# A change to a kernel

A Trainium2 kernel in raw Bass. Each change is traced through the code before it is run; then its result is given, and at the end why.

## The inputs

From the reference program:

~~~python
D_MODEL = 1024
BATCH = 1
SEQ = 512
DEPTH = 2
HEAD_DIM = 64
GROUP_HEADS = 4
GROUP_WIDTH = GROUP_HEADS * HEAD_DIM
N_GROUPS = 4
MIX_WIDTH = N_GROUPS * GROUP_WIDTH
BLOCK = 128
NEG_INF = -1e30
FOX_H = GROUP_HEADS
FOX_BIAS_INIT = 3.0
MLA_H = GROUP_HEADS
MLA_Q_RANK = D_MODEL // 4
MLA_KV_RANK = D_MODEL // 8
MLA_NOPE = HEAD_DIM
MLA_ROPE = HEAD_DIM // 2
MLA_V = HEAD_DIM
ROPE_THETA = 10000.0
SB_H = GROUP_HEADS
SWA_H = GROUP_HEADS
SWA_KV_H = 2
WINDOW = 128
D_FF = ((8 * D_MODEL + 767) // 768) * 256
ALPHA = (2.0 * DEPTH) ** 0.25
BETA = (8.0 * DEPTH) ** -0.25
SPLIT_SIZES = (
    FOX_H * HEAD_DIM, FOX_H * HEAD_DIM, FOX_H * HEAD_DIM, FOX_H,
    MLA_Q_RANK, MLA_KV_RANK, MLA_ROPE,
    SB_H * HEAD_DIM, SB_H * HEAD_DIM, SB_H * HEAD_DIM,
    SWA_H * HEAD_DIM, SWA_KV_H * HEAD_DIM, SWA_KV_H * HEAD_DIM,
)
IN_WIDTH = sum(SPLIT_SIZES)
MIX_WIDTH_2 = D_MODEL
DA_WIDTH = MIX_WIDTH_2 // 2
SC_WIDTH = MIX_WIDTH_2 // 4
DA_HEAD_DIM = 64
Q_BLOCK = 128
def setup_inputs(seed=0):
    out = dict(first_inputs(seed))
    for name, value in second_inputs(seed + 1).items():
        if name != "x":
            out[name + "_2"] = value
    return out
def setup_inputs(seed=0):
    import zlib
    import numpy as np
    out = dict(_drawn_inputs(seed))
    spreads = {}
    factors = {'fox_b_f': 26.392,
     'mla_g_q': 8.0,
     'mla_g_kv': 4.183,
     'swa_sinks': 3.68,
     'mix_g': 2.832,
     'ffn1_norm_2': 4.28,
     'lam_k1_2': 5.857,
     'lam_k2_2': 8.0,
     'subln_gain_2': 20.45,
     'lru_conv_b_2': 13.626,
     'lru_ba_2': 170.939,
     'lru_bx_2': 64.0,
     'ffn2_norm_2': 6.345,
     'final_norm_2': 21.102,
     'mix_norm_2': 3.077,
     'lru_wa_2': 3.109}
    for name, (base, spread) in spreads.items():
        noise = np.random.default_rng([zlib.crc32(name.encode()), seed]).standard_normal(out[name].shape)
        drawn = base * np.exp(spread * noise) if base else spread * noise
        out[name] = __import__('jax').numpy.asarray(drawn.astype(out[name].dtype))
    for name, factor in factors.items():
        out[name] = (out[name] * factor).astype(out[name].dtype)
    return out
~~~

## The kernel

This version passes the check below. Parts that the changes do not touch are left out, as marked.

~~~python
from contextlib import ExitStack, contextmanager
import math
import numpy as np
import concourse.bass as bass
from concourse import mybir
F32 = mybir.dt.float32
F32R = mybir.dt.float32r
ALU = mybir.AluOpType
ACT = mybir.ActivationFunctionType
AX = mybir.AxisListType
P = 128
D = 1024
S = 512
DEPTH = 2
HD = 64
DC = D // P
TT = S // P
FF = 2816
FC = FF // P
# ... lines 20 to 23 left out
SLOTS = 4
UNIT = 8 * P
# ... lines 26 to 31 left out
C1 = dict(mix_g=0, ln1_g=8, ln1_b=16, ln2_g=24, ln2_b=32, g_q=40, g_kv=42, b_f=43, sink=44)
N1 = 48
C2 = dict(ffn1=0, mix=8, ffn2=16, sc_w=24, lru_w=30, lru_b=38, ba=40, bx=42, lam=44, subln=46,
# ... lines 35 to 38 left out
HALF = S // 2
KEPT = DC // 2 * P
PLAIN = 4
PAIRED = (FC - PLAIN) // 2
FFN_STARTS = dict(ffn=[B1_UNITS * l + B1_PROJ + DC for l in range(DEPTH)],
                  ffn1=[DEPTH * B1_UNITS + B2_UNITS * l for l in range(DEPTH)],
                  ffn2=[DEPTH * B1_UNITS + B2_UNITS * l + FFN_UNITS + B2_PROJ + DC for l in range(DEPTH)])
GATE_UNITS = {}
# ... lines 47 to 53 stand in the diff
def raw_count(n):
    return 16 * (n // SLOTS + 1)
GROUPS = ("fox", "mla", "stick", "swa")
T5W = 3 * P
HALVES = (slice(0, S // 2), slice(S // 2, S))
LN_HALVED = dict(ln1=DC - 2, ln2=DC - 1)
LN_LAG = 3
FIRST_EARLY = 5
LN_STARTS = dict(ln1=((0, 0), (1, 0), (2, 0), (0, 1), (1, 1), (2, 1), (0, 2), (1, 2), (2, 2), (3, 0), (3, 1), (3, 2),
                      (0, 3), (1, 3), (2, 3), (3, 3), "stats", (0, 4), (1, 4), (2, 4), (3, 4), "factors",
                      (0, 5), (1, 5), (2, 5), (3, 5), (0, 6), (1, 6), (2, 6), (3, 6), (0, 7), (1, 7), (2, 7), (3, 7)),
                 ln2=((0, 0), (1, 0), (0, 1), (1, 1), (0, 2), (1, 2), "stats", (2, 0), (2, 1), (2, 2), (0, 3), (1, 3), (2, 3),
                      (0, 4), (1, 4), (2, 4), (3, 0), (3, 1), "factors", (0, 5), (1, 5), (2, 5), (3, 2), (3, 3), (0, 6), (1, 6),
                      (2, 6), (3, 4), (3, 5), (0, 7), (1, 7), (2, 7), (3, 6), (3, 7)))
LN_SOURCE = dict(ln1=("wo",), ln2=("ffn", "down"))
def ln_parts(tag):
    first = LN_HALVED[tag]
# ... lines 71 to 107 left out
    return next((key for key, _, end in DIFF_FILLERS if end == n), None)
# ... lines 109 to 126 left out
    return next((key for key, _, end in FILLERS if end == n), None)
def group_at(n, behind):
    g, at = divmod(n - GROUP_ITEMS - behind, GROUP_ITEMS)
    return GROUPS[g] if at == 0 and 0 <= g < len(GROUPS) - 1 else None
def t5_parts(bank):
    out = []
    for m in range(8):
        lo, hi = max(m * T5W, bank * S), min((m + 1) * T5W, (bank + 1) * S)
# ... lines 135 to 150 left out
        kept, self.lap = self.lap, (layer, l)
# ... lines 152 to 186 left out
    def done(self, key, n=1):
        key = self.here(key)
        assert key not in self.events, (self.name, key)
        self.total += n
        self.events[key] = [self.total, {}]
        self.open[-1].append(key)
        self.counts.found[self.name] = self.events
        return self.sem, n
# ... lines 195 to 203 left out
    def after(self, key, rounds=None):
        return self.sem, self.number(key, rounds)
# ... lines 206 to 218 left out
def build(nc, t, known):
    counts = Counts(known)
    loop = counts.loop
    with ExitStack() as ctx:
# ... lines 223 to 232 left out
        resid = sb("resid", [P, DC, S])
        raw = sb("raw", [P, SLOTS, UNIT])
        w_hi = sb("w_hi", [P, SLOTS, UNIT], F32R)
        w_sum, = overlay(("w_sum", [P, SLOTS, UNIT], F32))
        w_lo = sb("w_lo", [P, SLOTS, UNIT], F32R)
# ... lines 238 to 250 left out
        shift_weights, _, ln_sum, ln_squares, ln_square = overlay(
            ("shift_weights", [P, P], F32R), ("ahead_of_sums", [P, S - P], F32), ("ln_sum", [P, S], F32), ("ln_squares", [P, S], F32),
            ("ln_square", [P, 2, S], F32))
        _, shift_source = overlay(("ahead_of_squares", [P, 2 * S], F32), ("shift_source", [P, S], F32R))
        tails, = overlay(("tails", [P, 4, S], F32))
        _, parts = overlay(("ahead_of_parts", [P, S], F32), ("parts", [P, 4, HALF], F32))
        _, t5_lo = overlay(("factor_kept", [P, S], F32), ("t5_lo", [P, 8, 256], F32R))
# ... lines 258 to 261 left out
        h_hi, h_lo = overlay(("h_hi", [P, FC, S], F32R), ("h_lo", [P, FC, S], F32R))
        _, hidden = overlay(("place_of_hi", [P, FC, S], F32), ("hidden", [P, FC, S], F32))
        t_hi, t_lo, s_hi, s_lo = overlay(("t_hi", [P, 4, DC // 2, HALF], F32R), ("t_lo", [P, 4, DC // 2, HALF], F32R),
                                         ("s_hi", [P, 3, KEPT], F32R), ("s_lo", [P, 3, KEPT], F32R))
        _, t_sum, _, s_sum = overlay(("place_of_t_hi", [P, 4, DC // 2, HALF], F32), ("t_sum", [P, 4, DC // 2, HALF], F32),
                                     ("place_of_s_hi", [P, 3, KEPT], F32), ("s_sum", [P, 3, KEPT], F32))
        scaled_x = hidden[:, FC - DC:FC, :]
# ... lines 269 to 275 left out
        _, probs, probs_t = overlay(("kept_through_attention", [P, 30, S], F32), ("probs", [P, 8, S], F32),
# ... lines 277 to 282 left out
        _, da_k, mix_hi_late, da_v, _, sc_c, factor_squared, lru_x, lru_g, xr, gate_r, _, _, mix_lo_heads = overlay(
# ... lines 284 to 292 left out
        bucket_of, rel, rel_far, rel_rows, rel_hi, rel_lo, bucket_r, _, t5_row = overlay(
# ... lines 294 to 299 left out
        bank_s = [ctx.enter_context(nc.psum_tensor(f"bank_s{i}", [P, S], F32)) for i in range(4)]
# ... lines 301 to 338 left out
        x_hi = signal("x_hi")
# ... lines 340 to 343 left out
        act_step = signal("act_step")
        first_hi = signal("first_hi")
        v_read = signal("v_read", 2)
        end_read = signal("end_read")
        x_lo = signal("x_lo")
# ... lines 349 to 355 left out
        product = signal("product")
        dve_step = signal("dve_step")
        multiplied = signal("multiplied")
        weights_summed = signal("weights_summed")
        weights_hi = signal("weights_hi")
        weights_lo = signal("weights_lo")
# ... lines 362 to 364 left out
        def pair_slots(tag):
            a = (FFN_STARTS[tag][counts.lap[1]] + 2 * PLAIN) % SLOTS
            return a, a + 1
# ... lines 368 to 380 left out
        def _(sp):
# ... lines 382 to 400 left out
        def _(pool):
# ... lines 402 to 425 left out
        def _(pe):
# ... lines 427 to 476 left out
            def token_sums(key, source, n=0, bank=stat_bank):
                for tile in range(TT):
                    mm = pe.matmul(bank[:, n + tile:n + tile + 1], source[:, tile * P:(tile + 1) * P],
                                   ones[:, 0:1], start=True, stop=True, skip_group_check=True)
                mm.then_inc(*sums.done(key))
# ... lines 482 to 500 left out
            def ln_stats(tag, s):
                late = range(LN_HALVED[tag], DC) if s else ()
                last = LN_HALVED[tag] - 1 if s else DC - 1
# ... lines 504 to 508 left out
                for n, sources in enumerate((of_sums, of_squares)):
                    for _, ready in sources:
                        pe.wait_ge(*ready)
                    for t in range(2):
                        column = bank_s[0][:, 4 * s + 2 * n + t:4 * s + 2 * n + t + 1]
# ... lines 514 to 613 left out
            def final_sums(s, opened, closed):
                for tile in (2, 3, 0, 1):
                    column, rows = final_column(tile), slice(tile * P, (tile + 1) * P)
# ... lines 617 to 657 left out
            def gate_products(tag, at, j):
# ... lines 659 to 663 left out
                s2, s3, s4 = (part(s_hi[:, n, :], s_lo[:, n, :], 0) for n in range(3))
                x11, x12, x21, x22 = (lambda k, c=c, s=s: (xn_hi[:, c + k, HALVES[s]], xn_lo[:, c + k, HALVES[s]])
# ... lines 666 to 675 left out
                    return mm
                def split(name):
                    pe.wait_ge(weights_lo.sem, weights_lo.number((tag, "first", name)) + len(LO_PARTS) * j)
                pe.wait_ge(*c11_read.before((tag, at, "c11")))
                pe.wait_ge(*c12_read.before((tag, at, "c12")))
# ... lines 681 to 701 stand in the diff
                        project((tag, "pair", "up", k), v_bank)
                gate_products(tag, "last", PAIRED - 1)
                for k in range(2):
                    project((tag, "last", "up", k), v_bank)
            def second_hidden(tag):
# ... lines 707 to 709 left out
            def ffn(tag, split, stats, norm=None):
                project((tag, "gate0", 0), a_bank, split)
                project((tag, "up0", 0), v_bank, inside={3: lambda: square_sums(*stats)})
                project((tag, "gate0", 1), a_bank, inside={2: lambda: spread(stats[0])})
# ... lines 714 to 717 left out
            def ffn_halves(tag):
                def first_sums():
                    with counts.within("layer1", DEPTH - 1):
                        ready = added.after(("first", DC - 1, 1))
# ... lines 722 to 741 left out
            def late_half(tag, layer, l):
                def stats():
# ... lines 744 to 796 left out
            def swa_scores(pair, i):
                lo, n, cut = max(i - 1, 0) * P, (i + 1) * P, slice(i * P, (i + 1) * P)
# ... lines 799 to 886 left out
            def diff():
                def scores(item):
                    h, i = item
                    n, cut = (i + 1) * P, slice(i * P, (i + 1) * P)
                    lo = max(i - 1, 0) * P
# ... lines 892 to 945 left out
                ready = {0: a_read.after(("v2", 2)), 1: v_read.after(("k2", 1)), 2: v_read.after(("k2", 2)),
# ... lines 947 to 1087 left out
        def _(act):
# ... lines 1089 to 1101 left out
            def apply_norm(tag, groups, per, dest):
                for c in range(groups * per):
                    last = c % per == per - 1
# ... lines 1105 to 1142 left out
            def norm_ln(tag, columns, last=False):
# ... lines 1144 to 1155 left out
                def apply(s, at):
                    cut = HALVES[s]
                    for c in range(DC):
# ... lines 1159 to 1161 left out
                        act.activation(xn_hi[:, c, cut], resid[:, c, cut], ACT.Identity, scale=hi_gain, bias=hi_bias
                                       ).then_inc(*x_hi.done((tag, c, s)))
# ... lines 1164 to 1181 left out
                if last:
# ... lines 1183 to 1185 left out
            def pair_a_hi(tag, at, j):
                a, _ = pair_slots(tag)
                act.wait_ge(raw_in[a].sem, pair_raw(tag, j))
                act.activation(w_hi[:, a, :], raw[:, a, :], ACT.Copy).then_inc(*weights_hi.done((tag, at, "a")))
            def pair_22_hi(tag, at, j):
                _, b = pair_slots(tag)
                act.wait_ge(raw_in[b].sem, pair_raw(tag, j))
                act.activation(w_hi[:, b, KEPT:UNIT], raw[:, b, KEPT:UNIT], ACT.Copy).then_inc(*weights_hi.done((tag, at, "A22")))
            def pair_sums_hi(tag, at):
                _, b = pair_slots(tag)
                act.wait_ge(*weights_summed.after((tag, at, "S2")))
                act.activation(s_hi[:, 0:2, :], s_sum[:, 0:2, :], ACT.Copy).then_inc(*weights_hi.done((tag, at, "S23")))
# ... lines 1198 to 1217 stand in the diff
                pair_22_hi(tag, "first", 0)
                pair_sums_hi(tag, "first")
            def ffn(tag):
                def gate(n, k):
                    act.wait_ge(*w_used.after((tag, f"gate{n}", k)))
                    if n:
# ... lines 1224 to 1237 stand in the diff
                    act.activation(work[:, 1, :], work[:, 1, :], ACT.Silu).then_inc(*gated.done((tag, at, 1)))
                    act.wait_ge(*c12_read.after((tag, at, "c12")))
# ... lines 1240 to 1255 stand in the diff
            def ffn_scaled(tag, stats, kept=False):
# ... lines 1257 to 1263 stand in the diff
                        act.wait_ge(*product.after((tag, f"h{n - 1}", k)))
                    if n or not kept:
                        leave_bank(key)
                    act.wait_ge(*value.after(key))
# ... lines 1268 to 1274 stand in the diff
                        pair_22_hi(tag, at, j + 1)
                    for k, name in ((1, "c21"), (0, "c12")):
                        act.wait_ge(*value.after((tag, at, name)))
# ... lines 1278 to 1296 stand in the diff
                act.wait_ge(*last_read(key))
                act.activation(bank_s[s_read.slot(key, 4)][:, at:at + 1], par1[:, C1["sink"] + h:C1["sink"] + h + 1], ACT.Copy
                               ).then_inc(*s_read.done(key))
            def exp_item(key, slot, n, item):
                act.wait_ge(*row_max.after(key))
# ... lines 1302 to 1305 left out
            def keep_turned(n):
# ... lines 1307 to 1311 left out
                act.activation(probs2_t[:, h % 2, turned_at(i):turned_at(i) + i + 1, :],
                               a_bank(key)[:, 0:(i + 1) * P].rearrange("p (j q) -> p j q", q=P), ACT.Copy
                               ).then_inc(*a_read.done(key))
            heads = [(h, i) for h in range(4) for i in range(TT)]
            def keep_pair(m):
                tag, p, i = item_at(m)
                lo, n = first_block(tag, i), i + 1 - first_block(tag, i)
# ... lines 1319 to 1325 left out
            def stick_item(n):
                tag, p, i = item_at(n)
                w = (i + 1) * P
                for k, h in enumerate(PAIRS["stick"][p]):
# ... lines 1330 to 1334 left out
                    if item_at(n - 2)[0] == "stick":
                        _, q, j = item_at(n - 2)
# ... lines 1337 to 1573 left out
        def _(dve):
# ... lines 1575 to 1579 left out
            def split_lo(tag, c, source, hi=xn_hi, lo=xn_lo):
                dve.wait_ge(*x_hi.after((tag, c)))
                dve.tensor_tensor(lo[:, c, :], source, hi[:, c, :].bitcast(F32), ALU.subtract
                                  ).then_inc(*x_lo.done((tag, c)))
            def split_lo_half(tag, c, s):
                dve.wait_ge(*x_hi.after((tag, c, s)))
                dve.tensor_tensor(xn_lo[:, c, HALVES[s]], resid[:, c, HALVES[s]], xn_hi[:, c, HALVES[s]].bitcast(F32),
                                  ALU.subtract).then_inc(*x_lo.done((tag, c, s)))
# ... lines 1588 to 1596 left out
            def apply_norm(tag, groups, per, source, par, hi, lo):
                total = groups * per
                for c in range(total + 1):
                    if c < total:
                        g, last = c // per, c % per == per - 1
                        if c % per == 0:
                            dve.wait_ge(*sums.after((tag, "spread", g)))
                        if c >= 4:
                            dve.wait_ge(*x_lo.after((tag, c - 4)))
                        dve.scalar_tensor_tensor(out=work[:, c % 4, :], in0=source(c), scalar=par(c), in1=bank_s[g][:, :],
                                                 op0=ALU.mult, op1=ALU.mult
                                                 ).then_inc(*(scaled if last else value).done((tag, c)))
                    if c:
                        split_lo(tag, c - 1, work[:, (c - 1) % 4, :], hi, lo)
            def accumulate(tag, c, out, chunk, ready=None):
                if c:
                    if ready:
                        dve.wait_ge(*ready)
                    if c > 1:
                        dve.wait_ge(*added.after((tag, c - 1)))
# ... lines 1617 to 1625 stand in the diff
                dve.wait_ge(*x_hi.after((tag, c)))
                dve.scalar_tensor_tensor(out=xn_lo[:, c, :], in0=resid[:, c, :], scalar=par2[:, column + c:column + c + 1],
                                         in1=xn_hi[:, c, :].bitcast(F32), op0=ALU.mult, op1=ALU.subtract
                                         ).then_inc(*x_lo.done((tag, c)))
                sum_squares(tag, c)
            def times_factor(out, signalled, ready, source=None):
                dve.wait_ge(*ready)
# ... lines 1633 to 1641 left out
            def norm_ln(tag, ready, last=False):
# ... lines 1643 to 1647 left out
                def evict(c, s):
                    cut = ln_cut(s)
                    dve.wait_ge(*ready(c, s))
# ... lines 1651 to 1717 left out
                for c in range(2):
                    dve.wait_ge(*ready(c, None))
# ... lines 1720 to 1722 left out
                dve.tensor_tensor(shift_source[:, :], resid[:, 0, :], resid[:, 1, :], ALU.add).then_inc(*added.done((tag, "first")))
# ... lines 1724 to 1726 left out
                for c in range(2):
                    dve.tensor_tensor(resid[:, c, :], resid[:, c, :], bank_s[0][:, :], ALU.add).then_inc(*centered.done((tag, c)))
# ... lines 1729 to 1746 left out
                          8: lambda: variance(1), 9: lambda: factors(1)})
                if last:
                    for c in range(1, FIRST_EARLY):
                        first_add(c, 0)
                apply(1, {})
# ... lines 1752 to 1768 stand in the diff
                a, b = pair_slots(tag)
                w11, w21, w22 = raw[:, a, 0:KEPT], raw[:, b, 0:KEPT], raw[:, b, KEPT:UNIT]
                dve.wait_ge(raw_in[b].sem, pair_raw(tag, j))
                dve.tensor_tensor(w_sum[:, b, 0:KEPT], w21, w22, ALU.add).then_inc(*weights_summed.done((tag, at, "S1")))
                dve.wait_ge(raw_in[a].sem, pair_raw(tag, j))
                dve.tensor_tensor(s_sum[:, 1, :], w11, w21, ALU.subtract).then_inc(*weights_summed.done((tag, at, "S3")))
                dve.wait_ge(*weights_summed.after((tag, at, "S1")))
                dve.tensor_tensor(s_sum[:, 0, :], w_sum[:, b, 0:KEPT], w11, ALU.subtract
                                  ).then_inc(*weights_summed.done((tag, at, "S2")))
            def pair_a_lo(tag, at):
                a, _ = pair_slots(tag)
# ... lines 1780 to 1832 stand in the diff
                    dve.wait_ge(*w_used.after(up))
                    dve.tensor_tensor(hidden[:, at, :], work[:, k:k + 1, :], v_bank(up)[:, :].unsqueeze(1), ALU.mult).then_inc(*v_read.done(up))
                def first(n, k):
# ... lines 1836 to 1864 stand in the diff
                                      ).then_inc(*product.done(done))
                def first(n, k):
                    up = (tag, f"up{n}", k)
                    times_factor(work[:, k, :], value.done((tag, f"gate{n}", k)), a_read.after((tag, f"gate{n}", k)))
                    if n or not kept:
                        times_factor(work[:, 2 + k, :], v_read.done(up), w_used.after(up), v_bank(up)[:, :])
                        dve.wait_ge(*v_read.after(up))
                    else:
                        times_factor(work[:, 2 + k, :], value.done(up), v_read.after(up))
                        dve.wait_ge(*value.after(up))
                    times_up(k, slice(2 * n + k, 2 * n + k + 1), gated.after((tag, f"gate{n}", k)), up, (tag, f"h{n}", k))
                def finish(at, k, f):
                    up = (tag, at, "up", k)
                    times_factor(work[:, 2 + k, :], v_read.done(up), w_used.after(up), v_bank(up)[:, :])
                    dve.wait_ge(*v_read.after(up))
                    times_up(k, f, gated.after((tag, at, k)), up, (tag, at, k))
# ... lines 1881 to 1918 stand in the diff
            def down(tag, after_chunk):
                for c in range(DC):
                    key = (tag, "down", c)
                    dve.wait_ge(*down_ready(tag, c))
                    dve.scalar_tensor_tensor(out=resid[:, c, :], in0=v_bank(key)[:, :], scalar=0.5,
                                             in1=resid[:, c, :], op0=ALU.mult, op1=ALU.add).then_inc(*v_read.done(key))
                    after_chunk(c)
            def final_norm():
                def add_half(key, cut, ready):
                    dve.wait_ge(*ready)
                    dve.scalar_tensor_tensor(out=resid[:, key[2], cut], in0=v_bank(key)[:, cut], scalar=0.5,
                                             in1=resid[:, key[2], cut], op0=ALU.mult, op1=ALU.add).then_inc(*v_read.done(key))
                for c in range(DC - 1):
                    add_half(("ffn2", "down", c), slice(0, S), down_ready("ffn2", c))
                    accumulate("final", c, work[:, 2, :], lambda c: work[:, c % 2, :], squared.after(("final", c)))
                for s, cut in enumerate(HALVES):
# ... lines 1935 to 1948 left out
            def keep(key, ready, out, rows=slice(0, P), n=S):
                dve.wait_ge(*ready.after(key))
# ... lines 1951 to 2389 left out
        first = np.zeros((D, P), np.float32)
# ... lines 2391 to 2420 left out
        ends = _proj_units(a["w_out_2"][l])
# ... lines 2422 to 2465 left out
    at = np.arange(P)
# ... lines 2467 to 2485 left out
    return dict(ident=np.eye(P, dtype=f32), mask=causal, strict=strict,
                bucket_of=bucket_of, rope=np.ascontiguousarray(rope), alibi=np.ascontiguousarray(alibi))
# ... lines 2488 to 2490 left out
    return dict(_tables(), w_stream=_units(a), par1=par1, par2=par2, lru_w=lru_w,
                x=np.ascontiguousarray(a["x"][0].T.reshape(DC, P, S)),
                rel=a["rel_bias_2"], rel_far=np.tile(a["rel_bias_2"][BUCKETS - 1:], (BUCKETS, 1)))
def program(nc, ins):
    t = {name: nc.dram_tensor(f"in_{name}", a.shape, F32, kind="ExternalInput").ap() for name, a in ins.items()}
    t["out"] = nc.dram_tensor("out_0", (P, DC, S), F32, kind="ExternalOutput").ap()
    rows = nc.dram_tensor("t5_rows", (8, P, T5W), F32, kind="Internal")
# ... lines 2498 to 2513 left out
~~~

## The check

Each version is built for the chip and then run in the instruction-level simulator with its race detector on. The run must end, and the outputs must be finite and agree with the reference within bounds. A version can fail by a data race, a semaphore race, a deadlock, NaN or inf, wrong values, a read of memory that it has not written, or a refusal by the build. The simulator fills memory that was never written with NaN and refuses most reads of bytes that still belong to an earlier tile.

## Change 1, to the kernel above

~~~diff
--- before.py
+++ after.py
@@ -47,7 +47,10 @@
 for start in FFN_STARTS["ffn"] + [FFN_STARTS[tag][l] for l in range(DEPTH) for tag in ("ffn1", "ffn2")]:
     for j in range(PAIRED):
         GATE_UNITS[start + 2 * PLAIN + 4 * j] = len(GATE_UNITS)
-LO_PARTS = ("a", "A22", "S23", "S1", "S4")
+LO_PARTS = ("a", "S23", "S1", "A22", "S4")
+H_ORDER = (2, 3, 4, 5, 0, 1, *range(6, FC))
+H_AHEAD = dict(u3=2, c22=1, c11=1, c21=0, c12=2)
+H_UPS = (8, 12)
 RAW_FREE = LO_PARTS.index("A22") + 1
 def split_count(n):
     return SLOTS + n + 1
@@ -681,21 +684,24 @@
                 split("a")
                 multiply(bank_11, w11, x11).then_inc(*multiplied.done((tag, at, "p1")))
                 split("S23")
+                pe.wait_ge(*x_lo.after((tag, "t", 1)))
                 multiply(bank_22, s2, t2).then_inc(*multiplied.done((tag, at, "p6")))
+                pe.wait_ge(*x_lo.after((tag, "t", 2)))
                 multiply(bank_21, s3, t3).then_inc(*multiplied.done((tag, at, "p7")))
                 split("S1")
+                pe.wait_ge(*x_lo.after((tag, "t", 0)))
                 multiply(bank_12, s1, t1).then_inc(*multiplied.done((tag, at, "p5")))
                 pe.wait_ge(*act_step.after((tag, at, "p1")))
                 multiply(bank_11, w12, x21, True).then_inc(*multiplied.done((tag, at, "p2")))
                 pe.wait_ge(*combined.after((tag, at, "u3")))
+                pe.wait_ge(*x_lo.after((tag, "t", 3)))
+                split("A22")
                 multiply(bank_21, w22, t4, True).then_inc(*multiplied.done((tag, at, "p4")))
                 split("S4")
                 pe.wait_ge(*combined.after((tag, at, "c22")))
                 multiply(bank_12, s4, x22, True, {0: half_used.done((tag, at, "gates"), 2), 1: w_used.done((tag, at, "gates"), 2)}
                          ).then_inc(*multiplied.done((tag, at, "p3")))
             def ffn_paired(tag):
-                for n in range(4):
-                    pe.wait_ge(*x_lo.after((tag, "t", n)))
                 with loop(pe, tag, PAIRED - 1) as i:
                     gate_products(tag, "pair", i)
                     for k in range(2):
@@ -1198,20 +1204,25 @@
                 act.activation(w_hi[:, b, 0:KEPT], w_sum[:, b, 0:KEPT], ACT.Copy).then_inc(*weights_hi.done((tag, at, "S1")))
                 act.wait_ge(*weights_summed.after((tag, at, "S4")))
                 act.activation(s_hi[:, 2, :], s_sum[:, 2, :], ACT.Copy).then_inc(*weights_hi.done((tag, at, "S4")))
-            def tokens_hi(tag):
-                for n in (0, 2, 1, 3):
+            def tokens_hi(tag, *ns):
+                for n in ns:
                     act.wait_ge(*weights_summed.after((tag, "t", n)))
                     act.activation(t_hi[:, n, :, :], t_sum[:, n, :, :], ACT.Copy).then_inc(*x_hi.done((tag, "t", n)))
             def keep_p1(tag, at):
                 act.wait_ge(*multiplied.after((tag, at, "p1")))
                 act.activation(parts[:, 0, :], bank_11, ACT.Copy).then_inc(*act_step.done((tag, at, "p1")))
-            def hidden_hi(tag, ready):
-                act.wait_ge(*multiplied.after((tag, "last", "p3")))
+            def hidden_hi(tag, f):
+                act.activation(h_hi[:, f, :], hidden[:, f, :], ACT.Copy).then_inc(*x_hi.done((tag, "h", f)))
+            def hidden_hi_early(tag, ready, ends, fs):
+                act.wait_ge(*multiplied.after((tag, "last", ends)))
                 act.wait_ge(*ready("pair", 1))
-                for f in range(FC):
-                    if f >= FC - 2:
-                        act.wait_ge(*ready("last", f - FC + 2))
-                    act.activation(h_hi[:, f, :], hidden[:, f, :], ACT.Copy).then_inc(*x_hi.done((tag, "h", f)))
+                for f in fs:
+                    hidden_hi(tag, f)
+            def hidden_hi_rest(tag, ready):
+                hidden_hi_early(tag, ready, "p3", H_ORDER[8:FC - 2])
+                for k in range(2):
+                    act.wait_ge(*ready("last", k))
+                    hidden_hi(tag, FC - 2 + k)
             def first_pair_hi(tag):
                 act.wait_ge(*w_used.after((tag, "up1", 0)))
                 pair_a_hi(tag, "first", 0)
@@ -1224,14 +1235,21 @@
                         act.wait_ge(*v_read.after((tag, f"up{n - 1}", k)))
                     act.activation(work[:, k, :], a_bank((tag, f"gate{n}", k))[:, :], ACT.Silu
                                    ).then_inc(*a_read.done((tag, f"gate{n}", k)))
+                def ready(at, k):
+                    return v_read.after((tag, at, "up", k))
                 def pair(at, j):
                     keep_p1(tag, at)
+                    if at == "last":
+                        hidden_hi_early(tag, ready, "p7", H_ORDER[0:4])
                     act.wait_ge(*multiplied.after((tag, at, "p2")))
                     if at != "last":
                         pair_a_hi(tag, at, j + 1)
                     act.wait_ge(*combined.after((tag, at, "c22")))
                     act.activation(work[:, 0, HALVES[0]], bank_11, ACT.Silu).then_inc(*c11_read.done((tag, at, "c11")))
-                    if at != "last":
+                    if at == "last":
+                        hidden_hi_early(tag, ready, "p5", H_ORDER[4:6])
+                        hidden_hi_early(tag, ready, "p4", H_ORDER[6:8])
+                    else:
                         act.wait_ge(*multiplied.after((tag, at, "p4")))
                         pair_22_hi(tag, at, j + 1)
                     act.wait_ge(*combined.after((tag, at, "c21")))
@@ -1240,16 +1258,17 @@
                     act.activation(work[:, 0, HALVES[1]], work[:, 0, HALVES[1]], ACT.Silu).then_inc(*gated.done((tag, at, 0)))
                     if at != "last":
                         pair_sums_hi(tag, at)
+                tokens_hi(tag, 0, 2, 1)
                 gate(0, 0)
                 gate(0, 1)
-                tokens_hi(tag)
+                tokens_hi(tag, 3)
                 gate(1, 0)
                 first_pair_hi(tag)
                 gate(1, 1)
                 with loop(act, tag, PAIRED - 1) as i:
                     pair("pair", i)
                 pair("last", None)
-                hidden_hi(tag, lambda at, k: v_read.after((tag, at, "up", k)))
+                hidden_hi_rest(tag, ready)
             def keep_scaled_x(column, c):
                 act.activation(scaled_x[:, c, :], resid[:, c, :], ACT.Copy, scale=par2[:, column + c:column + c + 1]
                                ).then_inc(*act_step.done(("scaled_x", column, c)))
@@ -1257,7 +1276,12 @@
                 def leave_bank(key):
                     act.wait_ge(*w_used.after(key))
                     act.activation(work[:, key[2], :], a_bank(key)[:, :], ACT.Copy).then_inc(*a_read.done(key))
+                if kept:
+                    for c in range(DC):
+                        keep_scaled_x(C2["ffn1"], c)
                 root(stats, 1)
+                def ready(at, k):
+                    return product.after((tag, at, k))
                 def gate(n, k):
                     key = (tag, f"gate{n}", k)
                     if n:
@@ -1268,7 +1292,10 @@
                     act.activation(work[:, k, :], work[:, k, :], ACT.Silu).then_inc(*gated.done(key))
                 def pair(at, j):
                     keep_p1(tag, at)
-                    if at != "last":
+                    if at == "last":
+                        for ends, fs in (("p7", H_ORDER[0:4]), ("p5", H_ORDER[4:6]), ("p4", H_ORDER[6:8])):
+                            hidden_hi_early(tag, ready, ends, fs)
+                    else:
                         act.wait_ge(*multiplied.after((tag, at, "p2")))
                         pair_a_hi(tag, at, j + 1)
                         act.wait_ge(*multiplied.after((tag, at, "p4")))
@@ -1278,19 +1305,22 @@
                         act.activation(work[:, k, :], work[:, k, :], ACT.Silu).then_inc(*gated.done((tag, at, k)))
                     if at != "last":
                         pair_sums_hi(tag, at)
+                if kept:
+                    tokens_hi(tag, 0, 2, 1, 3)
                 gate(0, 0)
                 gate(0, 1)
+                if not kept:
+                    tokens_hi(tag, 0, 2, 1, 3)
                 if kept:
-                    for c in range(DC):
-                        keep_scaled_x(C2["ffn1"], c)
-                tokens_hi(tag)
+                    first_pair_hi(tag)
                 gate(1, 0)
-                first_pair_hi(tag)
+                if not kept:
+                    first_pair_hi(tag)
                 gate(1, 1)
                 with loop(act, tag, PAIRED - 1) as i:
                     pair("pair", i)
                 pair("last", None)
-                hidden_hi(tag, lambda at, k: product.after((tag, at, k)))
+                hidden_hi_rest(tag, ready)
             def write_sink(key, n, k):
                 _, p, i = item_at(n)
                 h, at = PAIRS["swa"][p][k], min(i + 1, 2) * P
@@ -1617,9 +1647,10 @@
                     dve.tensor_tensor(out, chunk(0) if c == 1 else out, chunk(c), ALU.add).then_inc(*added.done((tag, c)))
             def sum_squares(tag, c):
                 accumulate(tag, c, work[:, 2, :], lambda c: work[:, c % 2, :], squared.after((tag, c)))
-            def factor(tag):
+            def factor(tag, ahead=lambda: None):
                 dve.wait_ge(*sums.after((tag, "sum")))
                 inverse_root(tag, 1, D, 1e-6)
+                ahead()
                 dve.wait_ge(*sums.after((tag, "spread", 0)))
                 step(dve.tensor_copy(scale_by[:, :], bank_s[0][:, :]), (tag, "factor"))
             def gained_lo(tag, column, c):
@@ -1752,17 +1783,16 @@
                 if last:
                     for c in range(FIRST_EARLY, DC):
                         first_add(c, 0)
-            def token_sums(tag, x):
+            def token_sum(tag, x, *ns):
                 x11, x12, x21, x22 = (x[:, c:c + DC // 2, HALVES[s]] for c in (0, DC // 2) for s in range(2))
-                for n, left, right in ((0, x12, x11), (2, x22, x12), (1, x22, 0), (3, x21, 1)):
-                    if isinstance(right, int):
-                        dve.wait_ge(*weights_summed.after((tag, "t", right)))
-                        right = t_sum[:, right, :, :]
+                for n in ns:
+                    if n in (1, 3):
+                        dve.wait_ge(*weights_summed.after((tag, "t", n // 2)))
+                    left, right = ((x12, x11), (x22, t_sum[:, 0, :, :]), (x22, x12), (x21, t_sum[:, 1, :, :]))[n]
                     dve.tensor_tensor(t_sum[:, n, :, :], left, right, ALU.subtract).then_inc(*weights_summed.done((tag, "t", n)))
-                for n in (0, 2, 1, 3):
+            def token_lo(tag, *ns):
+                for n in ns:
                     dve.wait_ge(*x_hi.after((tag, "t", n)))
-                    if n == 1:
-                        dve.wait_ge(*weights_summed.after((tag, "t", 3)))
                     dve.tensor_tensor(t_lo[:, n, :, :], t_sum[:, n, :, :], t_hi[:, n, :, :].bitcast(F32), ALU.subtract
                                       ).then_inc(*x_lo.done((tag, "t", n)))
             def pair_sums(tag, at, j):
@@ -1780,53 +1810,65 @@
                 dve.wait_ge(*weights_hi.after((tag, at, "a")))
                 dve.tensor_tensor(w_lo[:, a, :], raw[:, a, :], w_hi[:, a, :].bitcast(F32), ALU.subtract
                                   ).then_inc(*weights_lo.done((tag, at, "a")))
-            def pair_lo(tag, at):
-                a, b = pair_slots(tag)
+            def pair_last_sum(tag, at):
+                a, _ = pair_slots(tag)
                 dve.wait_ge(*weights_summed.after((tag, at, "S2")))
                 dve.tensor_tensor(s_sum[:, 2, :], raw[:, a, KEPT:UNIT], s_sum[:, 0, :], ALU.subtract
                                   ).then_inc(*weights_summed.done((tag, at, "S4")))
-                dve.wait_ge(*weights_hi.after((tag, at, "A22")))
-                dve.tensor_tensor(w_lo[:, b, KEPT:UNIT], raw[:, b, KEPT:UNIT], w_hi[:, b, KEPT:UNIT].bitcast(F32), ALU.subtract
-                                  ).then_inc(*weights_lo.done((tag, at, "A22")))
-                dve.wait_ge(*weights_hi.after((tag, at, "S23")))
-                dve.wait_ge(*weights_summed.after((tag, at, "S4")))
-                dve.tensor_tensor(s_lo[:, 0:2, :], s_sum[:, 0:2, :], s_hi[:, 0:2, :].bitcast(F32), ALU.subtract
-                                  ).then_inc(*weights_lo.done((tag, at, "S23")))
-                dve.wait_ge(*weights_hi.after((tag, at, "S1")))
-                dve.tensor_tensor(w_lo[:, b, 0:KEPT], w_sum[:, b, 0:KEPT], w_hi[:, b, 0:KEPT].bitcast(F32), ALU.subtract
-                                  ).then_inc(*weights_lo.done((tag, at, "S1")))
-                dve.wait_ge(*weights_hi.after((tag, at, "S4")))
-                dve.tensor_tensor(s_lo[:, 2, :], s_sum[:, 2, :], s_hi[:, 2, :].bitcast(F32), ALU.subtract
-                                  ).then_inc(*weights_lo.done((tag, at, "S4")))
-            def first_pair(tag):
+            def pair_lo(tag, at, *names):
+                _, b = pair_slots(tag)
+                for name in names:
+                    lo, whole, hi = dict(S23=(s_lo[:, 0:2, :], s_sum[:, 0:2, :], s_hi[:, 0:2, :]),
+                                         S1=(w_lo[:, b, 0:KEPT], w_sum[:, b, 0:KEPT], w_hi[:, b, 0:KEPT]),
+                                         A22=(w_lo[:, b, KEPT:UNIT], raw[:, b, KEPT:UNIT], w_hi[:, b, KEPT:UNIT]),
+                                         S4=(s_lo[:, 2, :], s_sum[:, 2, :], s_hi[:, 2, :]))[name]
+                    dve.wait_ge(*weights_hi.after((tag, at, name)))
+                    if name == "S23":
+                        dve.wait_ge(*weights_summed.after((tag, at, "S4")))
+                    dve.tensor_tensor(lo, whole, hi.bitcast(F32), ALU.subtract).then_inc(*weights_lo.done((tag, at, name)))
+            def first_pair(tag, between=lambda name: None):
                 dve.wait_ge(*w_used.after((tag, "up1", 0)))
                 pair_sums(tag, "first", 0)
                 pair_a_lo(tag, "first")
-                pair_lo(tag, "first")
+                pair_last_sum(tag, "first")
+                for name in LO_PARTS[1:]:
+                    pair_lo(tag, "first", name)
+                    between(name)
             p1, u2, u3 = (parts[:, n, :] for n in range(3))
-            def combine_early(tag, at):
+            def combine_early(tag, at, ahead=lambda name: None):
                 dve.wait_ge(*act_step.after((tag, at, "p1")))
                 dve.wait_ge(*multiplied.after((tag, at, "p6")))
                 dve.tensor_tensor(u2, p1, bank_22, ALU.add).then_inc(*combined.done((tag, at, "u2")))
                 dve.wait_ge(*multiplied.after((tag, at, "p7")))
                 dve.wait_ge(*combined.after((tag, at, "u2")))
                 dve.tensor_tensor(u3, u2, bank_21, ALU.add).then_inc(*combined.done((tag, at, "u3")))
+                ahead("u3")
                 dve.wait_ge(*multiplied.after((tag, at, "p5")))
                 dve.wait_ge(*combined.after((tag, at, "u3")))
                 dve.tensor_tensor(work[:, 1, HALVES[1]], u3, bank_12, ALU.add).then_inc(*combined.done((tag, at, "c22")))
+                ahead("c22")
             def combine_21(tag, at):
                 dve.wait_ge(*multiplied.after((tag, at, "p4")))
                 dve.tensor_tensor(work[:, 1, HALVES[0]], u2, bank_21, ALU.add).then_inc(*combined.done((tag, at, "c21")))
             def combine_12(tag, at):
                 dve.wait_ge(*multiplied.after((tag, at, "p3")))
                 dve.tensor_tensor(work[:, 0, HALVES[1]], u2, bank_12, ALU.add).then_inc(*c12_read.done((tag, at, "c12")))
-            def last_hidden(tag, finish):
-                for f in range(FC):
-                    if f in (FC // 2 - 1, FC - 2):
-                        finish(f // (FC // 2))
-                    dve.wait_ge(*x_hi.after((tag, "h", f)))
-                    dve.tensor_tensor(h_lo[:, f, :], hidden[:, f, :], h_hi[:, f, :].bitcast(F32), ALU.subtract
-                                      ).then_inc(*x_lo.done((tag, "h", f)))
+            def hidden_lo(tag):
+                done = []
+                def some(n):
+                    for f in H_ORDER[len(done):len(done) + n]:
+                        dve.wait_ge(*x_hi.after((tag, "h", f)))
+                        dve.tensor_tensor(h_lo[:, f, :], hidden[:, f, :], h_hi[:, f, :].bitcast(F32), ALU.subtract
+                                          ).then_inc(*x_lo.done((tag, "h", f)))
+                        done.append(f)
+                def ahead(name):
+                    some(H_AHEAD.get(name, 0))
+                def rest(finish):
+                    for k, at in enumerate(H_UPS):
+                        some(at - len(done))
+                        finish(k)
+                    some(FC - len(done))
+                return ahead, rest
             def ffn(tag):
                 def times_up(k, at, gate, up):
                     dve.wait_ge(*gate)
@@ -1836,29 +1878,43 @@
                     times_up(k, slice(2 * n + k, 2 * n + k + 1), a_read.after((tag, f"gate{n}", k)), (tag, f"up{n}", k))
                 def finish(at, k, f):
                     times_up(k, f, gated.after((tag, at, k)), (tag, at, "up", k))
+                ahead, rest = hidden_lo(tag)
                 def pair(at, j):
-                    combine_early(tag, at)
+                    extra = ahead if at == "last" else lambda name: None
+                    combine_early(tag, at, extra)
                     if at != "last":
                         pair_sums(tag, at, j + 1)
                         pair_a_lo(tag, at)
+                    extra("c11")
                     combine_21(tag, at)
+                    extra("c21")
                     combine_12(tag, at)
+                    extra("c12")
                     if at != "last":
-                        pair_lo(tag, at)
+                        pair_last_sum(tag, at)
+                        pair_lo(tag, at, *LO_PARTS[1:])
+                token_sum(tag, resid, 0, 2, 1)
                 first(0, 0)
                 first(0, 1)
-                token_sums(tag, resid)
+                token_sum(tag, resid, 3)
                 first(1, 0)
-                first_pair(tag)
+                token_lo(tag, 1, 2)
+                first_pair(tag, lambda name: token_lo(tag, dict(S1=0, A22=3)[name]) if name in ("S1", "A22") else None)
                 first(1, 1)
                 with loop(dve, tag, PAIRED - 1) as i:
                     pair("pair", i)
                     for k in range(2):
                         finish("pair", k, bass.ds(i * 2 + (PLAIN + k), 1))
                 pair("last", None)
-                last_hidden(tag, lambda k: finish("last", k, slice(FC - 2 + k, FC - 1 + k)))
+                rest(lambda k: finish("last", k, slice(FC - 2 + k, FC - 1 + k)))
             def ffn_scaled(tag, stats, kept=False):
-                factor(stats)
+                def tokens():
+                    dve.wait_ge(*act_step.after(("scaled_x", C2[tag], DC - 1)))
+                    token_sum(tag, scaled_x, 0, 2, 1, 3)
+                def kept_tokens():
+                    tokens()
+                    token_lo(tag, 0, 2)
+                factor(stats, kept_tokens if kept else lambda: None)
                 def times_up(k, at, gate, up, done):
                     dve.wait_ge(*gate)
                     dve.tensor_tensor(hidden[:, at, :], work[:, k:k + 1, :], work[:, 2 + k:3 + k, :], ALU.mult
@@ -1881,38 +1937,47 @@
                 def scale_part(k, s, signalled):
                     dve.tensor_tensor(work[:, k, HALVES[s]], work[:, k, HALVES[s]], scale_by[:, HALVES[s]], ALU.mult
                                       ).then_inc(*signalled)
+                ahead, rest = hidden_lo(tag)
                 def pair(at, j):
-                    combine_early(tag, at)
+                    extra = ahead if at == "last" else lambda name: None
+                    combine_early(tag, at, extra)
                     dve.wait_ge(*multiplied.after((tag, at, "p2")))
                     dve.tensor_tensor(work[:, 0, HALVES[0]], bank_11, scale_by[:, HALVES[0]], ALU.mult
                                       ).then_inc(*c11_read.done((tag, at, "c11")))
                     dve.wait_ge(*combined.after((tag, at, "c22")))
                     scale_part(1, 1, value.done((tag, at, "c22")))
+                    extra("c11")
                     if at != "last":
                         pair_sums(tag, at, j + 1)
                         pair_a_lo(tag, at)
                     combine_21(tag, at)
                     dve.wait_ge(*combined.after((tag, at, "c21")))
                     scale_part(1, 0, value.done((tag, at, "c21")))
+                    extra("c21")
                     combine_12(tag, at)
                     dve.wait_ge(*c12_read.after((tag, at, "c12")))
                     scale_part(0, 1, value.done((tag, at, "c12")))
+                    extra("c12")
                     if at != "last":
-                        pair_lo(tag, at)
+                        pair_last_sum(tag, at)
+                        pair_lo(tag, at, *LO_PARTS[1:])
                 first(0, 0)
                 first(0, 1)
-                column = C2[tag]
-                dve.wait_ge(*act_step.after(("scaled_x", column, DC - 1)))
-                token_sums(tag, scaled_x)
-                first(1, 0)
-                first_pair(tag)
+                if kept:
+                    first_pair(tag, lambda name: token_lo(tag, 1, 3) if name == "S23" else None)
+                    first(1, 0)
+                else:
+                    tokens()
+                    token_lo(tag, 0, 2, 1, 3)
+                    first(1, 0)
+                    first_pair(tag)
                 first(1, 1)
                 with loop(dve, tag, PAIRED - 1) as i:
                     pair("pair", i)
                     for k in range(2):
                         finish("pair", k, bass.ds(i * 2 + (PLAIN + k), 1))
                 pair("last", None)
-                last_hidden(tag, lambda k: finish("last", k, slice(FC - 2 + k, FC - 1 + k)))
+                rest(lambda k: finish("last", k, slice(FC - 2 + k, FC - 1 + k)))
             def down_ready(tag, c):
                 end = c * FC + FC - 1
                 return w_used.after((tag, "wd", end // 8)) if end % 8 == 7 else sums.after((tag, "down", c))
~~~

### Trace

1. Hunks in order.
- Constants: `LO_PARTS` reordered, `RAW_FREE` goes from 2 to 4, and `H_ORDER`, `H_AHEAD`, `H_UPS` are new.
- PE: the four `x_lo` token waits move into `gate_products`, and `split("A22")` is added before p4.
- ACT: `tokens_hi` takes a list, and `hidden_hi` is split into early and rest parts (`h_hi`, `multiplied`, `x_hi`). `ffn` and `ffn_scaled` are reordered, with `keep_scaled_x` before `root`.
- DVE: `factor` gains `ahead`. `token_sums` becomes `token_sum` and `token_lo`, and the wait on `(tag, "t", 3)` is dropped. `pair_lo` is split, `last_hidden` becomes `hidden_lo`, and both ffn bodies are reordered.

2. Layout. `_, t_sum, _, s_sum = overlay(("place_of_t_hi", ...` puts `t_sum` on the bytes of `t_lo` and `s_sum` on those of `s_lo`; `hidden` lies on `h_lo` likewise. Per partition `t_hi` is 4·4·256·4 = 16384 bytes, `t_lo` 16384, `s_hi` 6144 and `s_lo` 6144. The sum is 45056, which equals the 22·512·4 bytes of `h_hi`. If overlays share a base, as the sizes suggest, `h_hi[f]` for f 0..7 lies on `t_hi`, two f per n.

3. Does the early `h_hi` overwrite token operands still in use? H_ORDER[0:4] = 2,3,4,5 lies on `t_hi[1]` and `t_hi[2]`. These are read by p6 and p7, and the write waits for p7, issued after p6. The Trainium skill states that matmuls start and complete in program order. f 0,1 lies on `t_hi[0]`, read by p5, and waits for p5. f 6,7 lies on `t_hi[3]`, read by p4, and waits for p4. The others wait for p3, the last product. The waits close this.

4. Can the last pair deadlock? DVE takes f 2,3 after u3, f 4 after c22, f 5 at c11, none at c21, and f 0,1 at c12. ACT supplies 2..5 after p7, in `ffn` before its own p2 wait, and PE issues p7 ahead of p2. p4 needs u3, which DVE issues before `ahead("u3")`. f 0,1 need p5, which in `ffn` is already past when ACT reaches that call and which PE issues ahead of p2 and p4. In `rest`, 6 are done; `some(2)` takes 6,7 after p4, then `finish(0)`, then H_ORDER[8:12] after p3, then `finish(1)`. The remainder ends with 20,21, where ACT waits for `ready("last", k)`. No cycle is formed.

5. Weight counts. DVE increments `weights_lo` in order a, S23, S1, A22, S4, five per pair, for "first" and for each loop trip. PE waits number("first", name) + 5·j: for j = 0, a middle j and j = 8 the named part is exactly the one that reaches that value. p4 reads `w22` after `split("A22")`. `RAW_FREE` = 4 still names the A22 increment. The S4 sum, which reads `raw[:, a, KEPT:UNIT]`, precedes it, and S23 waits for S4. The loader that uses the constant is left out. The count agrees.

6. Ordering in `ffn`. ACT runs `tokens_hi(0,2,1)`, two gates, then `tokens_hi(3)`; DVE runs sums 0,2,1, two firsts, sum 3, `first(1, 0)`. No wait is circular. Sum 3 reads `t_sum[1]`, and `token_lo(tag, 1, 2)` then overwrites those bytes. Is the read finished? `first(1, 0)` waits `a_read` of gate1, incremented by ACT after `tokens_hi(tag, 3)`, which waited for `weights_summed` of t 3. That chain closes it. `t_lo[0]` comes after `x_hi` of t 1, hence after sum 1 has read `t_sum[0]`. The opening reads of `resid` depend on norm lines left out.

7. Kept branch of `ffn_scaled`. DVE runs `token_sum` 0,2,1,3 and then `token_lo` 0,2. Sum 3 waited for t 1, so `t_sum[0]` is no longer being read. `token_lo(tag, 1, 3)` runs after S23 in `first_pair`. By then DVE has waited for weights_summed S1, a cumulative count that includes t 3. ACT has performed `tokens_hi` before `first_pair_hi`, so `token_lo(tag, 1, 3)` after S23 finds its `x_hi` values. `first_pair` needs up1's `w_used`, which needs the banks of gate0 and up0, in the kept case already released ahead of `ffn_scaled`. It closes by those counts.

8. Non-kept branch: `tokens()` issues `token_sum(tag, scaled_x, 0, 2, 1, 3)` and next comes `token_lo(tag, 0, 2, 1, 3)`. Sum 3 is `x21 - t_sum[:, 1, :, :]`. `t_lo[:, 1]` writes the same 4096 bytes, t_lo offset 4096..8191. What orders the write after the read? `token_lo` waits only `x_hi.after((tag, "t", 1))`. ACT increments that after `weights_summed.after((tag, "t", 1))`, which says nothing of sum 3. The waits for t 0 and t 2 rest on earlier counts. No DVE completion later than sum 3 is awaited before `t_lo[1]`.

9. The removed text was `if n == 1: dve.wait_ge(*weights_summed.after((tag, "t", 3)))`, in this very sequence. So this branch lost its only edge, while steps 6 and 7 found replacements elsewhere.

10. Can queue order close it? The Trainium skill states VectorE is strict FIFO and has a drain between ops, but also that the drain does not make a same-engine read-after-write safe. It measured no write-after-read; the stale effect disappears with one intervening op, and here `t_lo[0]` and `t_lo[2]` intervene. On silicon the values are likely right. Yet the code's other in-place overwrites carry an awaited completion. `pair_lo` retains `if name == "S23": dve.wait_ge(*weights_summed.after((tag, at, "S4")))` for the same kind of overwrite, although a Vector instruction stood between the two in the old order. A detector that accepts only semaphore order reports step 8.

11. Is the non-kept branch reached? `def ffn_scaled(tag, stats, kept=False)` defaults to it, and `if n or not kept` has code for it. The callers are left out; an ffn2 call with the default is plausible.

12. PE token waits in the loop: `x_lo.after((tag, "t", n))` names a fixed count once met, so later trips pass. `number` is left out, though `split` already calls it for outside keys in the loop.

13. Weighing. No cycle, no NaN source and no illegal operand appears. The one fault found is the unordered pair of step 8: the read of `t_sum[1]` by sum 3 and the write of `t_lo[1]`, both on VectorE in the non-kept `ffn_scaled`. It rests on the detector requiring a semaphore for a same-engine overwrite, as the removed wait and the retained S4 wait indicate. The forecast is a data race there; otherwise the version would pass.

Verdict before the run: it fails with a data race (chance of passing: 36 in 100).

### Result

The version passed the check. It also gave the right result on a Trainium2 chip.

## Why change 1 passed

A near version read memory that it had not written, or went out of bounds:

~~~text
RuntimeError: Attempt to read data for sbuf tensor t_sum (id: 51) accessed memory that's potentially conflicting with
  - t_lo (line 230, 
~~~

From that version to this one:

~~~diff
--- before.py
+++ after.py
@@ -685,11 +685,16 @@
                 multiply(bank_11, w11, x11).then_inc(*multiplied.done((tag, at, "p1")))
                 split("S23")
+                pe.wait_ge(*x_lo.after((tag, "t", 1)))
                 multiply(bank_22, s2, t2).then_inc(*multiplied.done((tag, at, "p6")))
+                pe.wait_ge(*x_lo.after((tag, "t", 2)))
                 multiply(bank_21, s3, t3).then_inc(*multiplied.done((tag, at, "p7")))
                 split("S1")
+                pe.wait_ge(*x_lo.after((tag, "t", 0)))
                 multiply(bank_12, s1, t1).then_inc(*multiplied.done((tag, at, "p5")))
                 pe.wait_ge(*act_step.after((tag, at, "p1")))
                 multiply(bank_11, w12, x21, True).then_inc(*multiplied.done((tag, at, "p2")))
                 pe.wait_ge(*combined.after((tag, at, "u3")))
+                pe.wait_ge(*x_lo.after((tag, "t", 3)))
+                split("A22")
                 multiply(bank_21, w22, t4, True).then_inc(*multiplied.done((tag, at, "p4")))
                 split("S4")
@@ -698,6 +703,4 @@
                          ).then_inc(*multiplied.done((tag, at, "p3")))
             def ffn_paired(tag):
-                for n in range(4):
-                    pe.wait_ge(*x_lo.after((tag, "t", n)))
                 with loop(pe, tag, PAIRED - 1) as i:
                     gate_products(tag, "pair", i)
@@ -1259,7 +1262,7 @@
                 gate(0, 0)
                 gate(0, 1)
+                tokens_hi(tag, 3)
                 gate(1, 0)
                 first_pair_hi(tag)
-                tokens_hi(tag, 3)
                 gate(1, 1)
                 with loop(act, tag, PAIRED - 1) as i:
@@ -1894,13 +1897,8 @@
                 first(0, 0)
                 first(0, 1)
+                token_sum(tag, resid, 3)
                 first(1, 0)
                 token_lo(tag, 1, 2)
-                def between(name):
-                    if name == "S1":
-                        token_lo(tag, 0)
-                        token_sum(tag, resid, 3)
-                    if name == "A22":
-                        token_lo(tag, 3)
-                first_pair(tag, between)
+                first_pair(tag, lambda name: token_lo(tag, dict(S1=0, A22=3)[name]) if name in ("S1", "A22") else None)
                 first(1, 1)
                 with loop(dve, tag, PAIRED - 1) as i:
~~~

It holds because each difference is taken before its bytes are overwritten. `t_sum` shares the bytes of `t_lo`, and sum 3 is `x21 - t_sum[:, 1, :, :]`, so it must run before `token_lo` writes row 1.

That order was easiest to break in the split sequence of DVE `ffn`. There `token_sum(tag, resid, 3)` stands before `first(1, 0)` and `token_lo(tag, 1, 2)`. `first(1, 0)` waits for `a_read` of gate1, which ACT increments after `tokens_hi(tag, 3)`. That call waited for `weights_summed` of t 3, so sum 3 has completed before `t_lo[1]` is written.

The near version called `token_lo(tag, 1, 2)` first and `token_sum(tag, resid, 3)` later, inside `between("S1")`. Its sum 3 therefore read `t_sum[1]` where `t_lo[1]` already lay, which fits the message: a read of `t_sum` conflicting with `t_lo`. The message is cut short and names no row; the code fixes it as row 1, the only row of `t_sum` that sum 3 reads.

ACT's `tokens_hi(tag, 3)` had stood after `first_pair_hi(tag)`; moving it before `gate(1, 0)` supplies the semaphore chain. The deciding rule, that most reads of bytes now held by another tensor are refused, comes from the message and the stated check.

The trace in hindsight. Step 13 went wrong; step 8 is true as far as it goes. Step 8 found that, in the non-kept `ffn_scaled`, no semaphore orders `t_lo[1]` after sum 3. The code does show that: both accesses are on VectorE, the read comes first, and `t_lo[0]` and `t_lo[2]` stand between.

Step 13 assumed that the detector demands a semaphore for this pair, inferring it from the removed wait and the retained S4 wait. A wait in older code does not show that it is needed. Step 10 cited the Trainium skill, which gives VectorE as strict FIFO and says one intervening operation removed the measured stale read; that speaks of silicon, not of the detector. It then set this aside.

The pass shows that the version was accepted. No run isolates how the detector treats this pair, and the chip's right result is the separate evidence for silicon. If the default branch is called, the passing version has the pair.

Step 6 was right and closed the near version's fault exactly. The counts in steps 2, 4 and 5 stand.

To carry over. When sums and their low parts share bytes and a change splits their sequence, check that every difference reading a sum precedes the low part written over it. A dropped wait before a same-engine write after a read does not by itself establish a race: another awaited completion may cover the pair, as in step 6.
